# A change to a kernel

A Trainium2 kernel in raw Bass. Each change is traced through the code before it is run; then its result is given, and at the end why.

## The inputs

From the reference program:

~~~python
D_MODEL = 1024
BATCH = 1
SEQ = 512
DEPTH = 1
CHUNK = 64
MIX_WIDTH = D_MODEL
POOL_WIDTH = MIX_WIDTH // 2
POOL_WINDOWS = (2, 4, 8, 16)
POOL_GROUPS = len(POOL_WINDOWS)
POOL_GROUP_DIM = POOL_WIDTH // POOL_GROUPS
ATTN_WIDTH = MIX_WIDTH - POOL_WIDTH
HEAD_DIM = 64
N_Q_HEADS = ATTN_WIDTH // HEAD_DIM
N_KV_HEADS = 2
GQA_GROUP = N_Q_HEADS // N_KV_HEADS
KV_WIDTH = N_KV_HEADS * HEAD_DIM
WINDOW = 128
WINDOW_CHUNKS = max(1, int(round(WINDOW / CHUNK)))
IN_WIDTH = POOL_WIDTH + ATTN_WIDTH + 2 * KV_WIDTH
PEER_HEADS = 8
PEER_NKEYS = 128
PEER_EXPERTS = PEER_NKEYS * PEER_NKEYS
PEER_TOPK = 16
PEER_QDIM = 256
PEER_HALF = PEER_QDIM // 2
PEER_TOKEN_BLOCK = 128
PLE_DIM = 256
LN_EPS = 1e-5
DEEPNORM_ALPHA = (2.0 * DEPTH) ** 0.25
DEEPNORM_BETA = (8.0 * DEPTH) ** -0.25
kernel_name = "hybrid_pool_swa_peer_deepnorm"
_drawn_inputs = setup_inputs
def setup_inputs(seed: int = 0) -> dict:
    key = jax.random.key(seed)
    ks = jax.random.split(key, 24)
    f32 = jnp.float32
    D = D_MODEL
    nrm = lambda k, shape, sc: jax.random.normal(k, shape, f32) * sc
    return {
        "x": nrm(ks[0], (BATCH, SEQ, D), 1.0),
        "p": nrm(ks[1], (DEPTH, BATCH, SEQ, PLE_DIM), 1.0),
        "ln_in_g": 1.0 + nrm(ks[2], (D,), 0.02),
        "ln_in_b": nrm(ks[3], (D,), 0.02),
        "w_in": nrm(ks[4], (DEPTH, D, IN_WIDTH), D ** -0.5),
        "pool_w": nrm(ks[5], (DEPTH, POOL_GROUPS, POOL_GROUP_DIM, POOL_GROUP_DIM), POOL_GROUP_DIM ** -0.5),
        "pool_scale": 1.0 + nrm(ks[6], (DEPTH, POOL_WIDTH), 0.02),
        "attn_sinks": nrm(ks[7], (DEPTH, N_Q_HEADS), 0.5),
        "w_o": nrm(ks[8], (DEPTH, MIX_WIDTH, D), MIX_WIDTH ** -0.5 * DEEPNORM_BETA),
        "ln1_g": 1.0 + nrm(ks[9], (DEPTH, D), 0.02),
        "ln1_b": nrm(ks[10], (DEPTH, D), 0.02),
        "peer_wq": nrm(ks[11], (DEPTH, D, PEER_HEADS * PEER_QDIM), D ** -0.5),
        "peer_subkeys": nrm(ks[12], (DEPTH, PEER_HEADS, 2, PEER_NKEYS, PEER_HALF), PEER_HALF ** -0.5),
        "peer_u": nrm(ks[13], (DEPTH, PEER_EXPERTS, D), D ** -0.5),
        "peer_v": nrm(ks[14], (DEPTH, PEER_EXPERTS, D), DEEPNORM_BETA),
        "ple_w": nrm(ks[15], (DEPTH, PLE_DIM, D), PLE_DIM ** -0.5 * DEEPNORM_BETA),
        "ple_gate_w": nrm(ks[16], (DEPTH, D, D), D ** -0.5),
        "ple_gate_b": nrm(ks[17], (DEPTH, D), 0.01),
        "ln2_g": 1.0 + nrm(ks[18], (DEPTH, D), 0.02),
        "ln2_b": nrm(ks[19], (DEPTH, D), 0.02),
    }
def setup_inputs(seed=0):
    import zlib
    import numpy as np
    out = dict(_drawn_inputs(seed))
    spreads = {}
    factors = {'pool_scale': 2.742,
     'attn_sinks': 18.644,
     'ple_gate_b': 57.938,
     'ln2_g': 8.472,
     'ln2_b': 8.285}
    for name, (base, spread) in spreads.items():
        noise = np.random.default_rng([zlib.crc32(name.encode()), seed]).standard_normal(out[name].shape)
        drawn = base * np.exp(spread * noise) if base else spread * noise
        out[name] = __import__('jax').numpy.asarray(drawn.astype(out[name].dtype))
    for name, factor in factors.items():
        out[name] = (out[name] * factor).astype(out[name].dtype)
    return out
~~~

## The kernel

This version passes the check below. Parts that the changes do not touch are left out, as marked.

~~~python
from contextlib import ExitStack
import numpy as np
import concourse.bass as bass
from concourse import mybir
F32 = mybir.dt.float32
F16 = mybir.dt.float16
U32 = mybir.dt.uint32
ALU = mybir.AluOpType
ACT = mybir.ActivationFunctionType
AX = mybir.AxisListType
P = 128
D = 1024
T = 512
TT = T // P
ND = TT - 1
TD = ND * P
KD = D // P
HALF = 512
CHUNK = 64
HD = 64
NCH = T // CHUNK
PAIRS = 4
GROUPS = 4
WINDOWS = (2, 4, 8, 16)
PAD = 16
HEADS = 8
K = 16
NKEY = 128
N_IN, N_O, N_Q, N_G, N_U = 10, 8, 16, 8, 128
COLUMNS = ("k", "v", "q0", "q1", "u0", "q2", "u1", "q3", "u2", "u3")
IN_SBUF = {name: i + 1 for i, name in enumerate(COLUMNS)}
T_IN = 0
T_O = T_IN + N_IN
T_Q = T_O + N_O
T_G = T_Q + N_Q
T_U = T_G + N_G
AREA = 21500
RING = 4
SPLIT_AHEAD = 2
LOAD_AHEAD = 6
S_ACT = 16.0
S_W = 256.0
S_V = 16.0
S_G = 64.0
ALPHA = 2.0 ** 0.25
EPS = 1e-5
NEG = -1e30
LOWEST = -3.0e38
U_TOPK = 24
U_SOFTMAX = 8
U_GATES = TD // 8
POOL_FIRST, POOL_TILES = T_Q + SPLIT_AHEAD, N_Q + N_G + U_TOPK + U_SOFTMAX
U_EARLY = U_TOPK + U_SOFTMAX + U_GATES
N_BOTH = N_U - U_EARLY
T_BOTH = T_U + U_EARLY
T_LATE = T_BOTH + 2 * N_BOTH
N_LATE = U_EARLY
T_ALL = T_LATE + N_LATE
KEPT = 8
STORED = (N_LATE - KEPT) // 4
EIGHTS = N_BOTH // 8
TOK = 32
GCH = TD // TOK
HK = HEADS * K
ROW_RING = 4
EIGHT_DOTS = (20, 20, 20, 20)
EIGHT_SUMS = (24, 24)
assert U_GATES + sum(EIGHT_DOTS) == HK and sum(EIGHT_SUMS) + N_LATE == HK
assert len(EIGHT_DOTS) + len(EIGHT_SUMS) == EIGHTS and N_LATE % 8 == 0
BATCH = 16
VG = 4
FINAL_ORDER = (ND, *range(ND))
POOL_ADDS = ((0, 2), (0, 1, 2), (0, 1, 2))
def norm_order(stage):
    return FINAL_ORDER if stage == 2 else range(TT)
def turn_bank(stage, i):
    return i % 4 if stage else i
def norm_batch(stage, i):
    return 0 if stage == 0 else 1 + TT * (stage - 1) + i
class Tile:
    def __init__(self, c, k=0, it=0):
        self.c, self.k, self.it = c, k, it
        self.n = c + k * it if k else c
        self.slot = c % RING
        self.round = c // RING + (k // RING) * it if k else c // RING
    def plus(self, d):
        return Tile(self.c + d, self.k, self.it)
    @property
    def scale(self):
        is_v = self.c >= T_LATE - 2 or T_BOTH + 3 <= self.c and (self.c - T_BOTH) % 2 == 1
        return S_V if is_v else S_W
class Tally:
    def __init__(self, eng, sem):
        self.eng, self.sem, self.count, self.turns = eng, sem, 0, 0
    def mark(self, instruction):
        instruction.then_inc(self.sem, 1)
        self.count += 1
    def settle(self):
        self.eng.wait_ge(self.sem, self.turns + self.count)
    def link(self, instruction):
        self.mark(instruction)
        self.settle()
def at_least(eng, sem, value):
    if isinstance(value, int) and value <= 0:
        return
    eng.wait_ge(sem, value)
def layer(nc, tiles, u_rows, v_rows, x, ple_in, ple_w, norms, gate_b, small, pool_w, subkeys, alibi, ident, iota_oh, iota_k,
          out):
    gelu_dram = nc.dram_tensor("gelu_scratch", [STORED, P, VG, TD], F32, kind="Internal").ap()
    gates_dram = nc.dram_tensor("gates_scratch", [GCH, P, P, TOK], F32, kind="Internal").ap()
    with ExitStack() as ctx:
        def sb(name, shape, dt=F32):
            return ctx.enter_context(nc.sbuf_tensor(name, shape, dt))
        def sem(name):
            return ctx.enter_context(nc.semaphore(name))
        bank = ctx.enter_context(nc.psum_tensor("bank", [P, 8, HALF], F32))
        raw = sb("raw", [P, RING, D])
        cut = sb("cut", [P, RING, 2, D], F16)
        hn = sb("hn", [P, TT, D])
        hT = sb("hT", [P, 2, KD, T], F16)
        norm_rows = sb("norm_rows", [P, 2, D])
# ... lines 122 to 125 left out
        variance = sb("variance", [P, TT])
        std = sb("std", [P, TT])
        rstd = sb("rstd", [P, TT])
        newton = sb("newton", [P, TT])
        shift = sb("shift", [P, TT])
        pool_scale_s = sb("pool_scale_s", [P, GROUPS])
        small_sb = sb("small_sb", [P, 8 + GROUPS + GROUPS * PAD])
        sink = small_sb[:, 0:8]
        pool_scale = small_sb[:, 8:8 + GROUPS]
        inv_count = small_sb[:, 8 + GROUPS:].rearrange("p (g t) -> p g t", g=GROUPS)
        ident_sb = sb("ident_sb", [P, P])
        iota_oh_sb = sb("iota_oh_sb", [P, NKEY], F16)
        iota_k_sb = sb("iota_k_sb", [P, K * K], F16)
        area = sb("area", [P, AREA])
        taken = [0]
        def part(shape, dt=F32):
            size = int(np.prod(shape)) * (2 if dt == F16 else 4) // 4
            a = area[:, taken[0]:taken[0] + size]
            taken[0] += size
            assert taken[0] <= AREA, taken
            if dt != F32:
                a = a.bitcast(dt)
            names = "abcd"[:len(shape)]
            if len(shape) > 1:
                a = a.rearrange(f"p ({' '.join(names)}) -> p {' '.join(names)}",
                                **{c: s for c, s in zip(names, shape)})
            return a
# ... lines 153 to 191 left out
        staged = part([2, 4, BATCH, 2], F16)
        gelu_out = sb("gelu_out", [P, VG, TD])
        ple_gate = sb("ple_gate", [P, 8, HALF])
        ple_in_sb = gelu_out[:, :, :].rearrange("p s t -> p (s t)")[:, 0:2 * T].rearrange("p (k t) -> p k t", k=2)
        ple_w_sb = ple_gate[:, 0:4, :].rearrange("p (k a) n -> p k (a n)", k=2)
        ple_sb = sb("ple_sb", [P, 8, HALF])
        onehot = ple_gate[:, :, :].rearrange("p a b -> p (a b)").bitcast(F16).rearrange(
            "p (s t n) -> p s t n", s=4, t=BATCH)
        sparse_sum = ple_gate[:, 2 * ND:, :].rearrange("p a n -> p (a n)")
        expert_rows = ple_sb[:, :, :].rearrange("p (s a) n -> p s (a n)", s=ROW_RING)
        expert_f = sb("expert_f", [P, HK])
        expert_id = sb("expert_id", [P, HK], U32)
        dots_now = sb("dots_now", [P, 24])
# ... lines 205 to 212 left out
        assert taken[0] <= picks_at
        taken[0] = 0
        gelu_in = part([2, VG, TD])
        gates_in = part([2, GCH, VG, TOK])
        weight = part([RING, TD])
        weight_cut = part([RING, 2, TD], F16)
        ident_in, consts_in, tables_in, ple_loaded, subkeys_in, norms_in = (sem(n) for n in (
            "ident_in", "consts_in", "tables_in", "ple_loaded", "subkeys_in", "norms_in"))
        x_in = [sem(f"x_in{t}") for t in range(TT)]
        tile_in = [sem(f"tile_in{s}") for s in range(RING)]
        hi_cut, lo_cut, tile_used = sem("hi_cut"), sem("lo_cut"), sem("tile_used")
        raw_scaled = sem("raw_scaled")
        columns_out = sem("columns_out")
        stats_done, rstd_done, norm_done = sem("stats_done"), sem("rstd_done"), sem("norm_done")
        shift_done, centred, rows_scaled = sem("shift_done"), sem("centred"), sem("rows_scaled")
        turned, turned_hi, turned_lo = sem("turned"), sem("turned_hi"), sem("turned_lo")
        pads_zero, v_turned, v_band_done = sem("pads_zero"), sem("v_turned"), sem("v_band_done")
        s_done, s_out, max_done, exp_done, probs_done = (sem(n) for n in (
            "s_done", "s_out", "max_done", "exp_done", "probs_done"))
        probs_turned, probs_T_done, pv_done, o_hi, o_lo = (sem(n) for n in (
            "probs_turned", "probs_T_done", "pv_done", "o_hi", "o_lo"))
        pool_d_done, pool_prod, pool_own, scale_done, y_hi, y_lo = (sem(n) for n in (
            "pool_d_done", "pool_prod", "pool_own", "scale_done", "y_hi", "y_lo"))
# ... lines 236 to 257 left out
        def _(sp):
            def load(t):
                at_least(sp, lo_cut, t.plus(1 - RING).n)
                src = tiles[t.n] if isinstance(t.n, int) else tiles[bass.ds(t.n, 1)].rearrange("a p n -> (a p) n")
                sp.dma_start(raw[:, t.slot, :], src).then_inc(tile_in[t.slot], 16)
            def store_gelu(group, slot, expert):
                sp.wait_ge(columns_out, N_IN + N_Q + 1 + expert)
                dst = gelu_dram[group, :, slot, :] if isinstance(group, int) else \
                    gelu_dram[bass.ds(group, 1), :, slot, :].rearrange("a p t -> (a p) t")
                sp.dma_start(dst, gelu_out[:, slot, :]).then_inc(gelu_stored[slot], 16)
            def load_gates(group, first, parity):
                at_least(sp, weight_done, VG * (group - 1))
                sp.dma_start(gates_in[:, parity],
                             gates_dram[:, :, bass.ds(first, VG), :].rearrange("c p e t -> p c e t")
                             ).then_inc(gates_loaded[parity], 16)
            def load_gelu(group, parity):
                src = gelu_dram[group] if isinstance(group, int) else \
                    gelu_dram[bass.ds(group, 1)].rearrange("a p e t -> (a p) e t")
                sp.dma_start(gelu_in[:, parity], src).then_inc(gelu_loaded[parity], 16)
            def load_norms(stage):
                at_least(sp, norm_done, TT * stage)
                sp.dma_start(norm_rows[:], norms[stage].partition_broadcast(P)).then_inc(norms_in, 16)
            for t in range(TT):
                sp.dma_start(hn[:, t, :], x[t * P:(t + 1) * P, :]).then_inc(x_in[t], 16)
            load_norms(0)
            sp.dma_start(ident_sb[:], ident).then_inc(ident_in, 16)
            load(Tile(0))
            load(Tile(1))
            load(Tile(2))
            sp.dma_start(alibi_sb, alibi).then_inc(consts_in, 16)
            sp.dma_start(small_sb[:], small).then_inc(consts_in, 16)
            sp.dma_start(pool_w_sb, pool_w).then_inc(consts_in, 16)
            load(Tile(3))
            sp.dma_start(ple_in_sb, ple_in).then_inc(ple_loaded, 16)
            sp.dma_start(ple_w_sb, ple_w).then_inc(ple_loaded, 16)
            sp.dma_start(iota_oh_sb[:], iota_oh).then_inc(tables_in, 16)
            sp.dma_start(iota_k_sb[:], iota_k).then_inc(tables_in, 16)
            sp.dma_start(gate_b_row[:], gate_b.partition_broadcast(P)).then_inc(tables_in, 16)
            load_norms(1)
            for n in range(4, T_Q + RING):
                load(Tile(n))
            sp.wait_ge(resid_done, 8)
            sp.dma_start(subkeys_sb, subkeys).then_inc(subkeys_in, 16)
            for n in range(T_Q + RING, T_Q + LOAD_AHEAD):
                load(Tile(n))
            load_norms(2)
            for n in range(T_Q, T_U):
# ... lines 305 to 371 left out
            for i, t in enumerate(FINAL_ORDER):
                sp.wait_ge(final_done, i + 1)
                sp.dma_start(out[t * P:(t + 1) * P, :], hn[:, t, :]).then_inc(stored, 16)
            sp.wait_ge(stored, 16 * TT)
        @block.gpsimd
        def _(pool):
            own = Tally(pool, pool_own)
            def add_b(stage):
                for i in POOL_ADDS[stage]:
                    pool.wait_ge(rows_scaled, TT * stage + i + 1)
                    done, before = (final_done, 0) if stage == 2 else (norm_done, TT * stage)
                    at_least(pool, done, before + i)
                    rows_t = hn[:, norm_order(stage)[i], :]
                    nc.gpsimd.tensor_tensor(rows_t, rows_t, norm_rows[:, 1, :], ALU.add).then_inc(done, 1)
            add_b(0)
            pool.wait_ge(pads_zero, 3)
            pool.wait_ge(consts_in, 16 * 3)
            for g in range(GROUPS):
                pool.wait_ge(columns_out, IN_SBUF[f"u{g}"])
                u = pool_u[:, g, :]
                cur, start, step, bufs = u, 0, 1, [pool_a, pool_b]
                while step < WINDOWS[g]:
                    start += step
# ... lines 395 to 404 left out
                nc.gpsimd.tensor_tensor(pool_d[:, g, :], pool_d[:, g, :], u[:, PAD:],
                                        ALU.subtract).then_inc(pool_d_done, 1)
            add_b(1)
            pool.wait_ge(lo_cut, POOL_FIRST)
            with pool.Fori(0, POOL_TILES // 4) as it:
                for j in range(4):
                    t = Tile(POOL_FIRST + j, 4, it)
                    pool.wait_ge(hi_cut, t.n + 1)
                    pool.wait_ge(tile_used, t.n - RING + 1)
                    nc.gpsimd.tensor_tensor(cut[:, t.slot, 1, :], raw[:, t.slot, :], cut[:, t.slot, 0, :],
                                            ALU.subtract).then_inc(lo_cut, 1)
            pool.wait_ge(ids_done, 1)
            pool.wait_ge(ple_added, ND)
            pool.wait_ge(gated, TT)
            for kind, table in ((0, u_rows), (1, v_rows)):
# ... lines 420 to 427 left out
        def _(pe):
            def ple_products(first):
                for b in (first, first + 1):
                    at_least(pe, ple_out, b - 1)
                    for k in range(2):
                        mm = nc.tensor.matmul(bank[:, 4 + b % 2, :], ple_in_sb[:, k, (b // 2) * P:(b // 2 + 1) * P],
                                              ple_w_sb[:, k, (b % 2) * HALF:(b % 2 + 1) * HALF],
                                              start=(k == 0), stop=(k == 1))
                    mm.then_inc(ple_prod, 1)
            def turn(stage, mine=range(2 * TT)):
                for i in mine:
                    t, kh = i // 2, i % 2
                    pe.wait_ge(norm_done, TT * stage + t + 1)
                    if stage:
                        pe.wait_ge(turned_hi, KD * stage + i - 3)
                        pe.wait_ge(turned_lo, KD * stage + i - 3)
                    for k in range(4):
                        last = nc.tensor.transpose(bank[:, turn_bank(stage, i), k * P:(k + 1) * P],
                                                   hn[:, t, (4 * kh + k) * P:(4 * kh + k + 1) * P], ident_sb[:])
                    last.then_inc(turned, 1)
            def columns(t, index, parity, width=T, first_bank=4):
                pe.wait_ge(lo_cut, t.n + 1)
                at_least(pe, columns_out, index - 1)
                for k in range(KD):
                    w = [cut[:, t.slot, part_, k * P:(k + 1) * P] for part_ in range(2)]
                    dst = bank[:, first_bank + parity, 0:width]
                    nc.tensor.matmul(dst, w[0], hT[:, 0, k, 0:width], start=(k == 0), stop=False)
                    nc.tensor.matmul(dst, w[0], hT[:, 1, k, 0:width], start=False, stop=False)
                    last = nc.tensor.matmul(dst, w[1], hT[:, 0, k, 0:width], start=False, stop=(k == KD - 1))
                last.then_inc(tile_used, 1)
            def tokens(t, lhs, first, last_tile, count=None, token_tiles=TT):
                pe.wait_ge(lo_cut, t.n + 1)
# ... lines 460 to 484 left out
            def values():
                pe.wait_ge(columns_out, 2)
                for c in range(NCH):
                    last = nc.tensor.transpose(bank[:, 6 + c // 4, (c % 4) * P:(c % 4 + 1) * P],
                                               vT[:, c * CHUNK:c * CHUNK + P], ident_sb[:])
                last.then_inc(v_turned, 1)
            def attn_scores(m):
                j, kv = m // 2, m % 2
                pe.wait_ge(columns_out, IN_SBUF[f"q{j}"])
                at_least(pe, s_out, m - 1)
                r = slice(kv * HD, (kv + 1) * HD)
                for c in range(NCH):
                    last = nc.tensor.matmul(
                        bank[(c % 2) * CHUNK:(c % 2 + 1) * CHUNK, m % 2, (c // 2) * P:(c // 2 + 1) * P],
                        qT[r, j, c * CHUNK:(c + 1) * CHUNK], kT[r, c * CHUNK:c * CHUNK + P],
                        start=True, stop=True, skip_group_check=True)
                last.then_inc(s_done, 1)
            def turn_probs(m, pooled=0):
                pe.wait_ge(probs_done, m + 1)
                at_least(pe, probs_T_done, m - 1)
                at_least(pe, y_lo, pooled)
                for t in range(TT):
                    last = nc.tensor.transpose(bank[:, 2 + m % 2, t * P:(t + 1) * P], probs[:, m % 2, t, :],
                                               ident_sb[:])
                last.then_inc(probs_turned, 1)
            def attend(m):
                j, kv = m // 2, m % 2
# ... lines 512 to 515 left out
                for c in range(NCH):
                    last = nc.tensor.matmul(bank[r, 6 + j % 2, c * CHUNK:(c + 1) * CHUNK], v_band[:, c, r],
                                            probs_T[:, m % 2, c * CHUNK:(c + 1) * CHUNK],
                                            start=True, stop=True, skip_group_check=True)
                last.then_inc(pv_done, 1)
            def pool_product(g, turned_m):
                pe.wait_ge(pool_d_done, g + 1)
                pe.wait_ge(probs_T_done, turned_m)
                at_least(pe, y_lo, g - 1)
                nc.tensor.matmul(bank[:, 2 + g % 2, :], pool_w_sb[:, g, :], pool_d[:, g, :],
                                 start=True, stop=True).then_inc(pool_prod, 1)
            pe.wait_ge(ident_in, 16)
            turn(0)
            pe.wait_ge(turned_lo, KD)
            pe.wait_ge(pads_zero, 3)
            pe.wait_ge(consts_in, 16 * 3)
            for n in range(3):
                columns(Tile(n), n, n % 2)
            values()
            attn_scores(0)
            columns(Tile(3), 3, 1)
            attn_scores(1)
            columns(Tile(4), 4, 0)
# ... lines 539 to 599 left out
            def retrieve(it):
                for j in range(4):
                    columns(Tile(T_Q + j, 4, it), N_IN + 4 * it + j, j % 2)
                    if j:
                        key_scores(4 * it + j - 1, j - 1, N_IN + 4 * it + j - 1)
                key_scores(4 * it + 3, 3, N_IN + 4 * it + 3)
# ... lines 606 to 639 left out
            def build_gates(it):
                for s in range(2):
                    for j in range(4):
                        c = U_TOPK + U_SOFTMAX + 4 * s + j
                        columns(Tile(T_U + c, 8, it), u_index + c + 8 * it, j % 2, TD, 6)
                        if j % 2:
                            gate_products(4 * it + 2 * s + j // 2, j // 2)
# ... lines 647 to 669 left out
            def late(e):
                fixed = isinstance(e, int)
                for v in range(8 - RING if fixed else 8):
                    t = Tile(T_LATE + 8 * e + v) if fixed else Tile(T_LATE + v, 8, e)
                    pe.wait_ge(weight_lo, N_BOTH + 8 * e + v + 1)
                    tokens(t, lambda a, v=v: weight_cut[:, v % RING, a, :], False, False, None, ND)
# ... lines 676 to 681 left out
        def _(act):
            def split_hi(t):
                act.wait_ge(tile_in[t.slot], 16 * (t.round + 1))
                at_least(act, tile_used, t.n - RING + 1)
                nc.scalar.activation(cut[:, t.slot, 0, :], raw[:, t.slot, :], ACT.Copy,
                                     scale=t.scale).then_inc(hi_cut, 1)
            def scale_and_split_hi(t):
                act.wait_ge(tile_in[t.slot], 16 * (t.round + 1))
                nc.scalar.activation(raw[:, t.slot, :], raw[:, t.slot, :], ACT.Copy,
                                     scale=S_W).then_inc(raw_scaled, 1)
                act.wait_ge(raw_scaled, t.n - POOL_FIRST + 1)
                act.wait_ge(tile_used, t.n - RING + 1)
                nc.scalar.activation(cut[:, t.slot, 0, :], raw[:, t.slot, :], ACT.Copy).then_inc(hi_cut, 1)
            def take_ple(first):
                for b in (first, first + 1):
                    act.wait_ge(ple_prod, b + 1)
                    nc.scalar.activation(ple_sb[:, b, :], bank[:, 4 + b % 2, :], ACT.Copy).then_inc(ple_out, 1)
            def turn_hi(stage, mine=range(2 * TT)):
                for i in mine:
                    t, kh = i // 2, i % 2
                    act.wait_ge(turned, KD * stage + i + 1)
                    nc.scalar.activation(hT[:, 0, 4 * kh:4 * kh + 4, t * P:(t + 1) * P],
                                         bank[:, turn_bank(stage, i), :].rearrange("p (k t) -> p k t", k=4), ACT.Copy,
                                         scale=S_ACT).then_inc(turned_hi, 1)
            def take(n, dst):
                act.wait_ge(tile_used, n + 1)
                nc.scalar.activation(dst, bank[:, 4 + n % 2, :], ACT.Copy,
                                     scale=1 / (S_W * S_ACT)).then_inc(columns_out, 1)
            def exponentials(m):
                act.wait_ge(max_done, m + 1)
                for t in range(TT):
                    nc.scalar.activation(probs[:, m % 2, t, :], probs[:, m % 2, t, :], ACT.Exp,
                                         bias=neg_max[:, m % 2, t:t + 1],
                                         accum_out=row_sum[:, m % 2, t:t + 1])
                nc.scalar.activation(sink_exp[:, m % 2, :], neg_max[:, m % 2, :], ACT.Exp,
                                     bias=sink[:, m:m + 1]).then_inc(exp_done, 1)
            def take_probs_T(m):
                act.wait_ge(probs_turned, m + 1)
                at_least(act, pv_done, m - 1)
                nc.scalar.activation(probs_T[:, m % 2, :], bank[:, 2 + m % 2, :], ACT.Copy).then_inc(probs_T_done, 1)
            def take_o(j):
                act.wait_ge(pv_done, 2 * j + 2)
                nc.scalar.activation(mixT[:, 0, j, :], bank[:, 6 + j % 2, :], ACT.Copy,
                                     scale=S_ACT).then_inc(o_hi, 1)
            def roots(stage, i=None):
                order = norm_order(stage)
                mine = range(TT) if i is None else (i,)
                cols = slice(0, TT) if i is None else slice(order[i], order[i] + 1)
                n = norm_batch(stage, i)
                act.wait_ge(stats_done, n + 1)
                nc.scalar.activation(std[:, cols], variance[:, cols], ACT.Sqrt).then_inc(rstd_done, 1)
                act.wait_ge(shift_done, n + 1)
                for m in mine:
                    t = order[m]
                    nc.scalar.activation(hn[:, t, :], hn[:, t, :], ACT.Identity, bias=shift[:, t:t + 1],
                                         scale=rstd[:, t:t + 1]).then_inc(centred, 1)
            def take_y(g):
                act.wait_ge(pool_prod, g + 1)
                act.wait_ge(scale_done, 1)
                nc.scalar.activation(mixT[:, 0, PAIRS + g, :], bank[:, 2 + g % 2, :], ACT.Copy,
                                     scale=pool_scale_s[:, g:g + 1]).then_inc(y_hi, 1)
            roots(0)
            split_hi(Tile(0))
            split_hi(Tile(1))
            turn_hi(0)
            act.wait_ge(pads_zero, 3)
            act.wait_ge(consts_in, 16 * 3)
            split_hi(Tile(2))
            take(0, kT[:, CHUNK:])
            split_hi(Tile(3))
            take(1, vT[:, CHUNK:])
            split_hi(Tile(4))
            take(2, qT[:, 0, :])
            act.wait_ge(v_turned, 1)
            for c in range(2):
                nc.scalar.activation(v_band[:, 4 * c:4 * c + 4, :],
                                     bank[:, 6 + c, :].rearrange("p (a b) -> p a b", a=4),
                                     ACT.Copy).then_inc(v_band_done, 1)
            split_hi(Tile(5))
            exponentials(0)
# ... lines 762 to 813 left out
            def take_scores(hp, j):
                act.wait_ge(scores_done, hp + 1)
                dst = scores[:, hp, :] if isinstance(hp, int) else \
                    scores[:, bass.ds(hp, 1), :].rearrange("p a n -> p (a n)")
                nc.scalar.activation(dst, bank[:, 6 + j % 2, :], ACT.Copy).then_inc(scores_out, 1)
# ... lines 819 to 897 left out
            def weight_high(i, slot, last_use):
                act.wait_ge(weight_done, i + 1)
                if last_use is not None:
                    act.wait_ge(tile_used, last_use + 1)
                nc.scalar.activation(weight_cut[:, slot, 0, :], weight[:, slot, :], ACT.Copy).then_inc(weight_hi, 1)
# ... lines 903 to 906 left out
            def v_tile(i):
                if isinstance(i, int) and i >= N_BOTH - 2:
                    return T_LATE + i - N_BOTH
                return T_BOTH + 3 + 2 * i
# ... lines 911 to 934 left out
            def late(e):
                fixed = isinstance(e, int)
                for v in range(8):
                    t = Tile(T_LATE + 8 * e + v) if fixed else Tile(T_LATE + v, 8, e)
                    if not fixed or t.n + SPLIT_AHEAD < T_ALL:
                        split_hi(t.plus(SPLIT_AHEAD))
                        weight_high(N_BOTH + 8 * e + v + 2, (v + 2) % RING, T_LATE + 8 * e + v + 2 - RING)
# ... lines 942 to 947 left out
        def _(dve):
            own = Tally(dve, dve_own)
            def split_lo(t):
                dve.wait_ge(hi_cut, t.n + 1)
                at_least(dve, tile_used, t.n - RING + 1)
                nc.vector.scalar_tensor_tensor(out=cut[:, t.slot, 1, :], in0=raw[:, t.slot, :], scalar=t.scale,
                                               in1=cut[:, t.slot, 0, :], op0=ALU.mult,
                                               op1=ALU.subtract).then_inc(lo_cut, 1)
            def turn_lo(stage):
                for i in range(2 * TT):
                    t, kh = i // 2, i % 2
                    dve.wait_ge(turned_hi, KD * stage + i + 1)
                    nc.vector.scalar_tensor_tensor(
                        out=hT[:, 1, 4 * kh:4 * kh + 4, t * P:(t + 1) * P],
                        in0=bank[:, turn_bank(stage, i), :].rearrange("p (k t) -> p k t", k=4), scalar=S_ACT,
                        in1=hT[:, 0, 4 * kh:4 * kh + 4, t * P:(t + 1) * P], op0=ALU.mult,
                        op1=ALU.subtract).then_inc(turned_lo, 1)
            def layer_norm(stage, i):
                t = norm_order(stage)[i]
                dve.wait_ge(centred, TT * stage + i + 1)
                dve.wait_ge(norms_in, 16 * (stage + 1))
                nc.vector.tensor_tensor(hn[:, t, :], hn[:, t, :], norm_rows[:, 0, :],
                                        ALU.mult).then_inc(rows_scaled, 1)
            def add_b(stage, i):
                t = norm_order(stage)[i]
                dve.wait_ge(rows_scaled, TT * stage + i + 1)
                done, before = (final_done, 0) if stage == 2 else (norm_done, TT * stage)
                at_least(dve, done, before + i)
                nc.vector.tensor_tensor(hn[:, t, :], hn[:, t, :], norm_rows[:, 1, :], ALU.add).then_inc(done, 1)
            def row_stats(t):
                for h in range(2):
                    own.mark(nc.vector.bn_stats(stats[:, t, 6 * h:6 * h + 6], hn[:, t, h * HALF:(h + 1) * HALF]))
            def row_moments(stage, eps, i=None):
                mine = range(TT) if i is None else (norm_order(stage)[i],)
                cols = slice(mine[0], mine[-1] + 1)
                own.settle()
                for t in mine:
                    own.mark(nc.vector.bn_aggr(moments[:, t, :], stats[:, t, :]))
                own.settle()
                nc.vector.tensor_scalar(variance[:, cols], moments[:, cols, 1], eps, None,
                                        ALU.add).then_inc(stats_done, 1)
                dve.wait_ge(rstd_done, norm_batch(stage, i) + 1)
                r, n = rstd[:, cols], newton[:, cols]
                own.link(nc.vector.reciprocal(r, std[:, cols]))
                own.link(nc.vector.tensor_tensor(n, r, r, ALU.mult))
                own.link(nc.vector.tensor_tensor(n, n, variance[:, cols], ALU.mult))
                own.link(nc.vector.tensor_scalar(n, n, -0.5, 1.5, ALU.mult, ALU.add))
                own.link(nc.vector.tensor_tensor(r, r, n, ALU.mult))
                nc.vector.scalar_tensor_tensor(out=shift[:, cols], in0=moments[:, cols, 0], scalar=-1.0, in1=r,
                                               op0=ALU.mult, op1=ALU.mult).then_inc(shift_done, 1)
# ... lines 998 to 1010 left out
            def normalise(m):
                dve.wait_ge(exp_done, m + 1)
                own.link(nc.vector.tensor_tensor(denom[:, m % 2, :], row_sum[:, m % 2, :], sink_exp[:, m % 2, :],
                                                 ALU.add))
                own.link(nc.vector.reciprocal(inv_den[:, m % 2, :], denom[:, m % 2, :]))
                nc.vector.tensor_tensor(probs[:, m % 2], probs[:, m % 2],
                                        inv_den[:, m % 2, :].unsqueeze(2).to_broadcast([P, TT, P]),
                                        ALU.mult).then_inc(probs_done, 1)
            def take_o(j):
                dve.wait_ge(o_hi, j + 1)
                nc.vector.scalar_tensor_tensor(out=mixT[:, 1, j, :], in0=bank[:, 6 + j % 2, :], scalar=S_ACT,
                                               in1=mixT[:, 0, j, :], op0=ALU.mult,
                                               op1=ALU.subtract).then_inc(o_lo, 1)
            def take_y(g):
                dve.wait_ge(y_hi, g + 1)
                nc.vector.scalar_tensor_tensor(out=mixT[:, 1, PAIRS + g, :], in0=bank[:, 2 + g % 2, :],
                                               scalar=pool_scale_s[:, g:g + 1], in1=mixT[:, 0, PAIRS + g, :],
                                               op0=ALU.mult, op1=ALU.subtract).then_inc(y_lo, 1)
            nc.vector.memset(kT[:, 0:CHUNK], 0.0).then_inc(pads_zero, 1)
            nc.vector.memset(vT[:, 0:CHUNK], 0.0).then_inc(pads_zero, 1)
            nc.vector.memset(pool_u[:, :, 0:PAD], 0.0).then_inc(pads_zero, 1)
            dve.wait_ge(pads_zero, 3)
            for t in range(TT):
                dve.wait_ge(x_in[t], 16)
                row_stats(t)
            row_moments(0, EPS)
            for i in range(TT):
                layer_norm(0, i)
            for i in (1, 3):
                add_b(0, i)
            split_lo(Tile(0))
            split_lo(Tile(1))
            turn_lo(0)
            split_lo(Tile(2))
            dve.wait_ge(consts_in, 16 * 3)
            nc.vector.tensor_scalar(pool_scale_s[:], pool_scale, S_ACT, None, ALU.mult).then_inc(scale_done, 1)
            dve.wait_ge(scale_done, 1)
            split_lo(Tile(3))
            split_lo(Tile(4))
            mask_and_max(0)
            split_lo(Tile(5))
# ... lines 1052 to 1083 left out
                split_lo(Tile(n))
            for t in range(TT):
                if t < TT - 1:
                    dve.wait_ge(mix_done, t + 1)
                else:
                    dve.wait_ge(tile_used, T_Q)
                for h in range(2):
                    rows_b = hn[:, t, h * HALF:(h + 1) * HALF]
                    nc.vector.scalar_tensor_tensor(out=rows_b, in0=bank[:, 2 * t + h, :],
                                                   scalar=1 / (S_W * S_ACT * ALPHA), in1=rows_b, op0=ALU.mult,
                                                   op1=ALU.add).then_inc(resid_done, 1)
                dve.wait_ge(resid_done, 2 * t + 2)
                row_stats(t)
# ... lines 1097 to 1102 left out
            for n in range(T_Q, T_Q + SPLIT_AHEAD):
                split_lo(Tile(n))
            def top16(values, index, source, spare):
                rows_n = source.shape[1]
                def settle():
                    own.settle()
                    own.mark(nc.vector.memset(word[:], 0.0))
# ... lines 1110 to 1156 left out
            def top_k(head):
                dve.wait_ge(scores_out, 2 * head + 2)
                top16(top_v.rearrange("p s t k -> p (s t) k"), top_i.rearrange("p s t k -> p (s t) k"),
                      scores[:, 2 * head:2 * head + 2, :].rearrange("p s (t n) -> p (s t) n", t=TT), replaced)
                add_sides()
                top16(sum_v, sum_i, sums, sums_rep)
                pick(head)
            GATES_OWN = 25
# ... lines 1165 to 1174 left out
            def add_gate_b(tt):
                dve.wait_ge(gate_lin, 2 * tt + 2)
                gate_t = ple_gate[:, 2 * tt:2 * tt + 2, :].rearrange("p a n -> p (a n)")
                nc.vector.tensor_tensor(gate_t, gate_t, gate_b_row[:], ALU.add).then_inc(gate_biased, 1)
# ... lines 1179 to 1206 left out
            def dot(j, g_round):
                dve.wait_ge(rows_in[j % ROW_RING], 16 * (g_round + 1))
                own.settle()
                own.mark(nc.vector.memset(word[:], 0.0))
                slot = expert_rows[:, j % ROW_RING, :]
                nc.vector.tensor_tensor_reduce(slot, slot, hn[:, ND, :], 1.0, 0.0, ALU.mult, ALU.add,
                                               dots_now[:, j:j + 1]).then_inc(rows_used, 1)
            def keep_dots(first, count):
                dve.wait_ge(rows_used, first + count)
                own.link(nc.vector.tensor_copy(dots[:, bass.ds(first, count)], dots_now[:, 0:count]))
# ... lines 1217 to 1246 left out
            def build_gates_loop(it):
                own.turns, own.count = GATES_OWN * (it - 1), before
                build_gates(it, False)
                keep_dots(8 * it, 8)
                assert own.count - before == GATES_OWN, own.count - before
# ... lines 1252 to 1254 left out
            def make_weight(i, slot, parity, rounds, values, ready, target):
                dve.wait_ge(gates_loaded[parity], 16 * (rounds + 1))
                dve.wait_ge(ready, target)
                at_least(dve, weight_lo, i - RING + 1)
                nc.vector.tensor_tensor(
                    weight[:, slot, :].rearrange("p (c t) -> p c t", t=TOK),
                    values.rearrange("p (c t) -> p c t", t=TOK),
                    gates_in[:, parity, :, slot, :], ALU.mult).then_inc(weight_done, 1)
            def make_both(e, q):
                i = 8 * e + q
                make_weight(i, q % RING, (q // 4) % 2, e + q // 8, gelu_out[:, q % VG, :], columns_out,
                            N_IN + N_Q + U_EARLY + i + 1)
# ... lines 1267 to 1274 left out
            def weight_low(i, slot):
                dve.wait_ge(weight_hi, i + 1)
                nc.vector.tensor_tensor(weight_cut[:, slot, 1, :], weight[:, slot, :], weight_cut[:, slot, 0, :],
                                        ALU.subtract).then_inc(weight_lo, 1)
            def weights_now(first, count):
                dve.wait_ge(rows_used, HK + first)
                own.link(nc.vector.tensor_copy(sparse_w_now[:, 0:count], sparse_w[:, bass.ds(first, count)]))
            def add_row(j, a, a_round):
                dve.wait_ge(rows_in[j % ROW_RING], 16 * (HK // ROW_RING + a_round + 1))
                dve.wait_ge(rows_used, HK + a)
                nc.vector.scalar_tensor_tensor(out=sparse_sum, in0=expert_rows[:, j % ROW_RING, :],
                                               scalar=sparse_w_now[:, j:j + 1], in1=sparse_sum,
                                               op0=ALU.mult, op1=ALU.add).then_inc(rows_used, 1)
# ... lines 1288 to 1321 left out
            def both_dots(e, first, count):
                both(e, lambda j: dot(j, first // ROW_RING + j // ROW_RING), count)
                keep_dots(first, count)
            def both_sums(e, first, count):
                weights_now(first, count)
                both(e, lambda j: add_row(j, first + j, first // ROW_RING + j // ROW_RING), count)
# ... lines 1328 to 1387 left out
def _tables():
# ... lines 1389 to 1392 left out
    alibi = np.tile(-slopes[None, :, None] * dist[:, None, :], (2, 1, 1)).astype(np.float32)
    counts = np.stack([1.0 / np.minimum(np.arange(1, PAD + 1), w) for w in WINDOWS]).astype(np.float32)
    counts = np.broadcast_to(counts.reshape(1, -1), (P, GROUPS * PAD))
    onehot = np.broadcast_to(np.arange(NKEY, dtype=np.float16)[None, :], (P, NKEY))
    keys = np.broadcast_to(np.repeat(np.arange(K, dtype=np.float16), K)[None, :], (P, K * K))
    return alibi, counts, np.eye(P, dtype=np.float32), onehot, keys
def kernel(x, p, ln_in_g, ln_in_b, w_in, pool_w, pool_scale, attn_sinks, w_o, ln1_g, ln1_b, peer_wq,
# ... lines 1400 to 1402 left out
    alibi, counts, ident, onehot, keys = _tables()
# ... lines 1404 to 1419 left out
    turns = np.stack([u[U_EARLY + 2:], v[U_EARLY:-2]], axis=1).reshape(-1, P, D)
    tiles = np.concatenate([by_columns(w_in, N_IN), by_rows(w_o), by_columns(a(peer_wq)[0], N_Q),
                            by_rows(a(ple_gate_w)[0]), u[:U_EARLY + 2], turns, v[-2:], v[:U_EARLY]])
    order = [m // 2 + 4 * (m % 2) for m in range(8)]
    small = np.concatenate([
        np.broadcast_to(a(attn_sinks)[0][order][None, :], (P, 8)),
        a(pool_scale)[0].reshape(GROUPS, P).T, counts], axis=1)
    arrays = {
        "tiles": c(tiles),
        "u_rows": c(a(peer_u)[0]),
        "v_rows": c(a(peer_v)[0]),
        "x": c(a(x).reshape(T, D)),
        "ple_in": c(a(p).reshape(T, 2, P).transpose(2, 1, 0)),
# ... lines 1433 to 1445 left out
    args = [nc.dram_tensor(f"{n}_dram", v_.shape, mybir.dt.from_np(v_.dtype), kind="ExternalInput").ap()
            for n, v_ in arrays.items()]
    out = nc.dram_tensor("out_dram", [T, D], F32, kind="ExternalOutput").ap()
# ... lines 1449 to 1452 left out
~~~

## The check

Each version is built for the chip and then run in the instruction-level simulator with its race detector on. The run must end, and the outputs must be finite and agree with the reference within bounds. A version can fail by a data race, a semaphore race, a deadlock, NaN or inf, wrong values, a read of memory that it has not written, or a refusal by the build. The simulator fills memory that was never written with NaN and refuses most reads of bytes that still belong to an earlier tile. The race detector takes semaphore waits and drains, with what follows from them, as order. Queue order serves between TensorE's matmuls and transposes, except in the row-tile case below; on another engine it does not order a compute instruction's write after an earlier compute instruction's read, whatever the distance. It also counts as data races, when nothing orders them, two engines on one PSUM bank and 32-partition quadrant, reads included; two matmuls from different row tiles of one tiling mode into one bank and quadrant; and two Pool instructions in which different Q7 cores both read or both write the same 16 partitions, the cores being counted from each operand's start partition. A wait on an engine's compute instruction covers its earlier compute instructions. Most reads of SBUF or PSUM bytes last written under another tensor's name are refused, padding included.

## Change 1, to the kernel above

~~~diff
--- before.py
+++ after.py
@@ -70,11 +70,11 @@
 BATCH = 16
 VG = 4
 FINAL_ORDER = (ND, *range(ND))
-POOL_ADDS = ((0, 2), (0, 1, 2), (0, 1, 2))
+POOL_ADDS = ((), (0, 1, 2), (0, 1, 2))
 def norm_order(stage):
     return FINAL_ORDER if stage == 2 else range(TT)
 def turn_bank(stage, i):
-    return i % 4 if stage else i
+    return i % 4 if stage else (0, 1, 2, 3, 5, 6, 7, 0)[i]
 def norm_batch(stage, i):
     return 0 if stage == 0 else 1 + TT * (stage - 1) + i
 class Tile:
@@ -129,10 +129,11 @@
         newton = sb("newton", [P, TT])
         shift = sb("shift", [P, TT])
         pool_scale_s = sb("pool_scale_s", [P, GROUPS])
-        small_sb = sb("small_sb", [P, 8 + GROUPS + GROUPS * PAD])
+        small_sb = sb("small_sb", [P, 8 + GROUPS + GROUPS * PAD + 2 * KD])
         sink = small_sb[:, 0:8]
         pool_scale = small_sb[:, 8:8 + GROUPS]
-        inv_count = small_sb[:, 8 + GROUPS:].rearrange("p (g t) -> p g t", g=GROUPS)
+        inv_count = small_sb[:, 8 + GROUPS:8 + GROUPS + GROUPS * PAD].rearrange("p (g t) -> p g t", g=GROUPS)
+        gain_cols = small_sb[:, 8 + GROUPS + GROUPS * PAD:].rearrange("p (w k) -> p w k", w=2)
         ident_sb = sb("ident_sb", [P, P])
         iota_oh_sb = sb("iota_oh_sb", [P, NKEY], F16)
         iota_k_sb = sb("iota_k_sb", [P, K * K], F16)
@@ -195,6 +196,7 @@
         ple_in_sb = gelu_out[:, :, :].rearrange("p s t -> p (s t)")[:, 0:2 * T].rearrange("p (k t) -> p k t", k=2)
         ple_w_sb = ple_gate[:, 0:4, :].rearrange("p (k a) n -> p k (a n)", k=2)
         ple_sb = sb("ple_sb", [P, 8, HALF])
+        x_turned = ple_sb
         onehot = ple_gate[:, :, :].rearrange("p a b -> p (a b)").bitcast(F16).rearrange(
             "p (s t n) -> p s t n", s=4, t=BATCH)
         sparse_sum = ple_gate[:, 2 * ND:, :].rearrange("p a n -> p (a n)")
@@ -216,8 +218,8 @@
         gates_in = part([2, GCH, VG, TOK])
         weight = part([RING, TD])
         weight_cut = part([RING, 2, TD], F16)
-        ident_in, consts_in, tables_in, ple_loaded, subkeys_in, norms_in = (sem(n) for n in (
-            "ident_in", "consts_in", "tables_in", "ple_loaded", "subkeys_in", "norms_in"))
+        ident_in, small_in, consts_in, tables_in, ple_loaded, subkeys_in, norms_in = (sem(n) for n in (
+            "ident_in", "small_in", "consts_in", "tables_in", "ple_loaded", "subkeys_in", "norms_in"))
         x_in = [sem(f"x_in{t}") for t in range(TT)]
         tile_in = [sem(f"tile_in{s}") for s in range(RING)]
         hi_cut, lo_cut, tile_used = sem("hi_cut"), sem("lo_cut"), sem("tile_used")
@@ -226,6 +228,7 @@
         stats_done, rstd_done, norm_done = sem("stats_done"), sem("rstd_done"), sem("norm_done")
         shift_done, centred, rows_scaled = sem("shift_done"), sem("centred"), sem("rows_scaled")
         turned, turned_hi, turned_lo = sem("turned"), sem("turned_hi"), sem("turned_lo")
+        gained_by_dve, gained_by_act = sem("gained_by_dve"), sem("gained_by_act")
         pads_zero, v_turned, v_band_done = sem("pads_zero"), sem("v_turned"), sem("v_band_done")
         s_done, s_out, max_done, exp_done, probs_done = (sem(n) for n in (
             "s_done", "s_out", "max_done", "exp_done", "probs_done"))
@@ -279,22 +282,23 @@
                 sp.dma_start(norm_rows[:], norms[stage].partition_broadcast(P)).then_inc(norms_in, 16)
             for t in range(TT):
                 sp.dma_start(hn[:, t, :], x[t * P:(t + 1) * P, :]).then_inc(x_in[t], 16)
-            load_norms(0)
             sp.dma_start(ident_sb[:], ident).then_inc(ident_in, 16)
+            sp.dma_start(small_sb[:], small).then_inc(small_in, 16)
             load(Tile(0))
             load(Tile(1))
             load(Tile(2))
             sp.dma_start(alibi_sb, alibi).then_inc(consts_in, 16)
-            sp.dma_start(small_sb[:], small).then_inc(consts_in, 16)
             sp.dma_start(pool_w_sb, pool_w).then_inc(consts_in, 16)
             load(Tile(3))
+            load_norms(0)
             sp.dma_start(ple_in_sb, ple_in).then_inc(ple_loaded, 16)
             sp.dma_start(ple_w_sb, ple_w).then_inc(ple_loaded, 16)
             sp.dma_start(iota_oh_sb[:], iota_oh).then_inc(tables_in, 16)
             sp.dma_start(iota_k_sb[:], iota_k).then_inc(tables_in, 16)
             sp.dma_start(gate_b_row[:], gate_b.partition_broadcast(P)).then_inc(tables_in, 16)
-            load_norms(1)
             for n in range(4, T_Q + RING):
+                if n == T_O + 4:
+                    load_norms(1)
                 load(Tile(n))
             sp.wait_ge(resid_done, 8)
             sp.dma_start(subkeys_sb, subkeys).then_inc(subkeys_in, 16)
@@ -383,9 +387,14 @@
                     at_least(pool, done, before + i)
                     rows_t = hn[:, norm_order(stage)[i], :]
                     nc.gpsimd.tensor_tensor(rows_t, rows_t, norm_rows[:, 1, :], ALU.add).then_inc(done, 1)
-            add_b(0)
+            pool.wait_ge(norms_in, 16)
+            pool.wait_ge(turned_lo, KD)
+            for t in range(TT):
+                nc.gpsimd.tensor_tensor(hn[:, t, :], hn[:, t, :], norm_rows[:, 0, :], ALU.mult).then_inc(rows_scaled, 1)
+                pool.wait_ge(rows_scaled, t + 1)
+                nc.gpsimd.tensor_tensor(hn[:, t, :], hn[:, t, :], norm_rows[:, 1, :], ALU.add).then_inc(norm_done, 1)
             pool.wait_ge(pads_zero, 3)
-            pool.wait_ge(consts_in, 16 * 3)
+            pool.wait_ge(consts_in, 16 * 2)
             for g in range(GROUPS):
                 pool.wait_ge(columns_out, IN_SBUF[f"u{g}"])
                 u = pool_u[:, g, :]
@@ -445,10 +454,21 @@
                         last = nc.tensor.transpose(bank[:, turn_bank(stage, i), k * P:(k + 1) * P],
                                                    hn[:, t, (4 * kh + k) * P:(4 * kh + k + 1) * P], ident_sb[:])
                     last.then_inc(turned, 1)
-            def columns(t, index, parity, width=T, first_bank=4):
+            def turn_columns():
+                pe.wait_ge(centred, TT)
+                for k in range(KD):
+                    if k == KD - 1:
+                        pe.wait_ge(gained_by_dve, 1)
+                    for t in range(TT):
+                        last = nc.tensor.transpose(bank[:, turn_bank(0, k), t * P:(t + 1) * P],
+                                                   hn[:, t, k * P:(k + 1) * P], ident_sb[:])
+                    last.then_inc(turned, 1)
+            def columns(t, index, parity, width=T, first_bank=4, as_turned=False):
                 pe.wait_ge(lo_cut, t.n + 1)
                 at_least(pe, columns_out, index - 1)
                 for k in range(KD):
+                    if as_turned:
+                        pe.wait_ge(turned_lo, k + 1)
                     w = [cut[:, t.slot, part_, k * P:(k + 1) * P] for part_ in range(2)]
                     dst = bank[:, first_bank + parity, 0:width]
                     nc.tensor.matmul(dst, w[0], hT[:, 0, k, 0:width], start=(k == 0), stop=False)
@@ -525,11 +545,12 @@
                 nc.tensor.matmul(bank[:, 2 + g % 2, :], pool_w_sb[:, g, :], pool_d[:, g, :],
                                  start=True, stop=True).then_inc(pool_prod, 1)
             pe.wait_ge(ident_in, 16)
-            turn(0)
-            pe.wait_ge(turned_lo, KD)
+            turn_columns()
+            columns(Tile(0), 0, 0, as_turned=True)
             pe.wait_ge(pads_zero, 3)
-            pe.wait_ge(consts_in, 16 * 3)
-            for n in range(3):
+            pe.wait_ge(consts_in, 16 * 2)
+            pe.wait_ge(small_in, 16)
+            for n in range(1, 3):
                 columns(Tile(n), n, n % 2)
             values()
             attn_scores(0)
@@ -731,7 +752,7 @@
                 act.wait_ge(stats_done, n + 1)
                 nc.scalar.activation(std[:, cols], variance[:, cols], ACT.Sqrt).then_inc(rstd_done, 1)
                 act.wait_ge(shift_done, n + 1)
-                for m in mine:
+                for m in mine if stage else range(2):
                     t = order[m]
                     nc.scalar.activation(hn[:, t, :], hn[:, t, :], ACT.Identity, bias=shift[:, t:t + 1],
                                          scale=rstd[:, t:t + 1]).then_inc(centred, 1)
@@ -740,12 +761,32 @@
                 act.wait_ge(scale_done, 1)
                 nc.scalar.activation(mixT[:, 0, PAIRS + g, :], bank[:, 2 + g % 2, :], ACT.Copy,
                                      scale=pool_scale_s[:, g:g + 1]).then_inc(y_hi, 1)
+            def gain(k):
+                act.wait_ge(turned, k + 1)
+                nc.scalar.activation(x_turned[:, k, :], bank[:, turn_bank(0, k), :], ACT.Identity,
+                                     bias=gain_cols[:, 1, k:k + 1],
+                                     scale=gain_cols[:, 0, k:k + 1]).then_inc(gained_by_act, 1)
+            def gained_hi(k):
+                act.wait_ge(gained_by_act if k % 2 else gained_by_dve, k // 2 + 1)
+                nc.scalar.activation(hT[:, 0, k, :], x_turned[:, k, :], ACT.Copy, scale=S_ACT).then_inc(turned_hi, 1)
             roots(0)
             split_hi(Tile(0))
+            act.wait_ge(small_in, 16)
+            gain(1)
+            gained_hi(0)
+            gain(3)
+            gained_hi(1)
+            gained_hi(2)
+            gain(5)
+            gained_hi(3)
+            gained_hi(4)
+            gain(7)
+            gained_hi(5)
+            gained_hi(6)
+            gained_hi(7)
             split_hi(Tile(1))
-            turn_hi(0)
             act.wait_ge(pads_zero, 3)
-            act.wait_ge(consts_in, 16 * 3)
+            act.wait_ge(consts_in, 16 * 2)
             split_hi(Tile(2))
             take(0, kT[:, CHUNK:])
             split_hi(Tile(3))
@@ -1034,15 +1075,35 @@
                 dve.wait_ge(x_in[t], 16)
                 row_stats(t)
             row_moments(0, EPS)
-            for i in range(TT):
-                layer_norm(0, i)
-            for i in (1, 3):
-                add_b(0, i)
+            dve.wait_ge(shift_done, 1)
+            for t in range(2, TT):
+                nc.vector.tensor_scalar(hn[:, t, :], hn[:, t, :], rstd[:, t:t + 1], shift[:, t:t + 1], ALU.mult,
+                                        ALU.add).then_inc(centred, 1)
             split_lo(Tile(0))
+            def gain(k):
+                dve.wait_ge(turned, k + 1)
+                nc.vector.tensor_scalar(x_turned[:, k, :], bank[:, turn_bank(0, k), :], gain_cols[:, 0, k:k + 1],
+                                        gain_cols[:, 1, k:k + 1], ALU.mult, ALU.add).then_inc(gained_by_dve, 1)
+            def gained_lo(k):
+                dve.wait_ge(turned_hi, k + 1)
+                nc.vector.scalar_tensor_tensor(out=hT[:, 1, k, :], in0=x_turned[:, k, :], scalar=S_ACT,
+                                               in1=hT[:, 0, k, :], op0=ALU.mult, op1=ALU.subtract).then_inc(turned_lo, 1)
+            dve.wait_ge(small_in, 16)
+            gain(0)
+            gain(2)
+            gained_lo(0)
+            gained_lo(1)
+            gain(4)
+            gained_lo(2)
+            gained_lo(3)
+            gain(6)
+            gained_lo(4)
+            gained_lo(5)
+            gained_lo(6)
+            gained_lo(7)
             split_lo(Tile(1))
-            turn_lo(0)
             split_lo(Tile(2))
-            dve.wait_ge(consts_in, 16 * 3)
+            dve.wait_ge(consts_in, 16 * 2)
             nc.vector.tensor_scalar(pool_scale_s[:], pool_scale, S_ACT, None, ALU.mult).then_inc(scale_done, 1)
             dve.wait_ge(scale_done, 1)
             split_lo(Tile(3))
@@ -1087,6 +1148,7 @@
                     dve.wait_ge(mix_done, t + 1)
                 else:
                     dve.wait_ge(tile_used, T_Q)
+                dve.wait_ge(norm_done, t + 1)
                 for h in range(2):
                     rows_b = hn[:, t, h * HALF:(h + 1) * HALF]
                     nc.vector.scalar_tensor_tensor(out=rows_b, in0=bank[:, 2 * t + h, :],
@@ -1423,7 +1485,7 @@
     order = [m // 2 + 4 * (m % 2) for m in range(8)]
     small = np.concatenate([
         np.broadcast_to(a(attn_sinks)[0][order][None, :], (P, 8)),
-        a(pool_scale)[0].reshape(GROUPS, P).T, counts], axis=1)
+        a(pool_scale)[0].reshape(GROUPS, P).T, counts, a(ln_in_g).reshape(KD, P).T, a(ln_in_b).reshape(KD, P).T], axis=1)
     arrays = {
         "tiles": c(tiles),
         "u_rows": c(a(peer_u)[0]),
~~~

### Trace

**Step 1. Hunks in order.**
- `POOL_ADDS[0]` becomes empty. `turn_bank(0, i)` maps to banks 0,1,2,3,5,6,7,0.
- `small_sb` grows by 16 floats. `inv_count` gets an upper bound; `gain_cols` is the tail, [P, 2, 8].
- `x_turned = ple_sb`, [P, 8, 512] fp32.
- New semaphores: `small_in`, `gained_by_dve`, `gained_by_act`.
- SP: `small` moves to `small_in`; `consts_in` keeps two DMAs; `load_norms(0)` goes after tile 3; `load_norms(1)` goes before tile 14.
- Pool: stage 0 gain and bias on `hn`, after `turned_lo` 8.
- PE: `turn_columns`, and `columns(..., as_turned=True)` for tile 0.
- ACT: centring only for rows 0 and 1; `gain` and `gained_hi`.
- DVE: centring for rows 2 and 3; `gain` and `gained_lo`; a `norm_done` wait in the residual loop.
- Host: `small` gains `ln_in_g` and `ln_in_b` columns.

**Step 2. Centring.** Is `hn` overwritten while `bn_stats` reads it? Each `bn_stats` is marked on `own`, and `row_moments` settles before `bn_aggr`. DVE then waits `shift_done` 1, and `rstd` was finished by `own.link`. ACT waits `shift_done` 1 too. Rows 0,1 (ACT) and 2,3 (DVE) are disjoint. The expression `mine if stage else range(2)` gives 0,1. `centred` reaches 2+2=4 = TT, and PE waits for the full 4, so the mix of increments is harmless. Stage 1 waits start at 5, as before.

**Step 3. Transposes and banks.** For k=0 PE writes bank 0 with `hn[:, t, 0:128]` at columns t*128, t=0..3: 512 fp32, one bank. k=4 goes to bank 5, k=5 to 6, k=6 to 7. k=7 reuses bank 0 after `gained_by_dve` 1, which is `gain(0)`, bank 0's only reader. DVE reads banks 0,2,5,7 (k=0,2,4,6), each after `turned` k+1. ACT reads 1,3,6,0 (k=1,3,5,7). No two engines meet in a bank.

`columns(Tile(0))` writes bank 4, outside that set. Can `columns(Tile(1))` hit bank 5 under `gain(4)`, since `columns_out` 0 is no wait? Tile 0's k=7 matmul waited for `turned_lo` 8. DVE's eighth `turned_lo` follows `gain(4)` and `gain(6)`, and needed `turned_hi` 8, hence `gained_by_act` 4. All PSUM reads are over by then, which also clears `values()` on 6,7 and `attn_scores` on 0,1.

**Step 4. The ACT–DVE handshake, by hand.** ACT: gain1 (`turned` 2), hi0 (`gained_by_dve` 1), gain3, hi1 (`gained_by_act` 1), hi2 (dve 2), gain5, hi3 (act 2), hi4 (dve 3), gain7, hi5 (act 3), hi6 (dve 4), hi7 (act 4). DVE: gain0, gain2, lo0 (`turned_hi` 1), lo1 (2), gain4, lo2 (3), lo3 (4), gain6, lo4 to lo7 (5 to 8).

A cycle? hi2 needs gain2, which precedes lo0. hi4 needs gain4, behind lo1; lo1 needs hi1, already earlier on ACT. hi6 needs gain6, behind lo3; lo3 needs hi3, earlier. gain7 needs PE's k=7, needing only gain0. PE needs no `turned_lo` while transposing. Every wait points backwards.

Same-engine read after write: ACT's hi1 reads `x_turned[:, 1]` behind its own `gained_by_act` wait. DVE's lo0 reads its own gain0 result through ACT's `turned_hi` 1, itself after `gained_by_dve` 1. The race detector needs such a wait or an explicit drain; the wait is there.

**Step 5. Values.** `reshape(KD, P).T` puts g[k*128+p] at (p,k). `small` has 8+4+64+8+8 columns, equal to `8 + GROUPS + GROUPS * PAD + 2 * KD`; w=0 is gain, w=1 bias. A transposed bank has feature k*128+p on partition p, so the pointer scalars fit. hi is fp16(16y), and lo is 16y minus hi, the former split. Tokens stand at t*128 in `hT[:, 0, k, :]`, the former layout. The PSUM input, [P,1] SBUF scalars and fp32 SBUF output are legal for both engines.

**Step 6. Who waits for `small_sb`?** ACT and DVE wait `small_in` 16 before their gains, covering `sink` and `pool_scale`. Pool reads `inv_count` (user line left out) with only `consts_in` 32. Unordered? Pool first waited `turned_lo` 8; those increments come from DVE after its `small_in` wait, so the landed DMA is carried transitively. The four printed `16 * 3` waits all became `16 * 2`; alibi and `pool_w` supply 32. No other use of the constant is printed.

**Step 7. `x_turned` over `ple_sb`.** Could `take_ple` overwrite it early? ACT there waits `ple_prod`. PE's calls are not printed, but the printed prefix up to `columns(Tile(4))` has none, so they lie behind tile 0's `turned_lo` 8, when the last reader is finished. It is the same tensor handle, and every k is written before it is read. The ple DMAs target other buffers.

**Step 8. Pool's rewrite of `hn`.** `turned_lo` 8 implies `turned` 8, so PE has finished reading. `norms_in` 16 comes from `load_norms(0)`, with no wait in front. Each add waits `rows_scaled` t+1 behind its multiply. Can Pool's wait for 4 be met by DVE's stage 1 multiply instead? That needs the finished output projection, whose `mixT` inputs include the pooled groups. `pool_d_done` is issued by Pool after stage 0, and a wait on it covers earlier Pool instructions. `y_hi` and `y_lo` then follow `pool_product`. DVE's stage 1 increments are therefore later.

`norm_done` reaches 4. SP's `load_norms(1)` waits for 4, when Pool has finished reading `norm_rows`; stage 1 increments need `norms_in` 32, so they cannot supply it. That wait sits at n=14, inside range(4, 22), and Pool's stage 0 needs nothing beyond tile 0, so no loop forms.

**Step 9. Residual.** DVE reads and writes `hn[:, t]` after `norm_done` t+1, Pool's own add for that row. PE's `turn(1)` still waits 5 and up. `turned`, `turned_hi` and `turned_lo` all end stage 0 at 8, as `KD * stage` assumes.

**Step 10. Tile splits.** `hi_cut` and `lo_cut` stay in tile order. `split_lo(Tile(0))` precedes `gain(0)` on DVE and needs `split_hi(Tile(0))`, which ACT issues right after `roots(0)`; PE's `lo_cut` 1 is met. Tile 1 follows the eight pairs on both engines. ACT's `take(0)` waits `tile_used` 1, which PE reaches without tile 2. `own` counts are untouched, because the removed calls used other semaphores. SBUF grows 64 bytes per partition; the total cannot be formed.

**Step 11. Weighing.** No printed line leaves an access unordered or a count short. The left-out segments could hide another `consts_in` wait, but none is shown. The riskiest access is PE's reuse of bank 5 by `columns(Tile(1))`; `pe.wait_ge(turned_lo, k + 1)` at k=7 in tile 0 closes it. Next is Pool's `inv_count` read, closed by `pool.wait_ge(turned_lo, KD)`. The forecast is that the version passes.

Verdict before the run: it passes the check (chance of passing: 88 in 100).

### Result

The version passed the check. It also gave the right result on a Trainium2 chip.

## Why change 1 passed

A near version deadlocked:

~~~text
DeadlockException: Deadlock detected!
simulate(): machine quiescent with 23 timeline(s) still parked — deadlock:
  Core 0: ACT waits for DVE, DVE waits for ACT.
  The program has branches, so an instruction said to be still to come may never run.
  Core 0: ACT is stuck at I-6248 (Activation, kernel.py:755): stats_done (Sem120) is 3 and must be >= 4. DVE I-7965 (TensorScalarPtr, kernel.py:1030) would add 1, but comes 8 instructions after I-7953, where DVE is stuck; 5 more instructions would add to it.
[cut]
~~~

From that version to this one:

~~~diff
--- before.py
+++ after.py
@@ -230,5 +230,4 @@
         turned, turned_hi, turned_lo = sem("turned"), sem("turned_hi"), sem("turned_lo")
         gained_by_dve, gained_by_act = sem("gained_by_dve"), sem("gained_by_act")
-        centred_by_dve = sem("centred_by_dve")
         pads_zero, v_turned, v_band_done = sem("pads_zero"), sem("v_turned"), sem("v_band_done")
         s_done, s_out, max_done, exp_done, probs_done = (sem(n) for n in (
@@ -457,6 +456,5 @@
                     last.then_inc(turned, 1)
             def turn_columns():
-                pe.wait_ge(centred, 2)
-                pe.wait_ge(centred_by_dve, 2)
+                pe.wait_ge(centred, TT)
                 for k in range(KD):
                     if k == KD - 1:
@@ -1081,5 +1079,5 @@
             for t in range(2, TT):
                 nc.vector.tensor_scalar(hn[:, t, :], hn[:, t, :], rstd[:, t:t + 1], shift[:, t:t + 1], ALU.mult,
-                                        ALU.add).then_inc(centred_by_dve, 1)
+                                        ALU.add).then_inc(centred, 1)
             split_lo(Tile(0))
             def gain(k):
~~~

`centred` is a running count over all stages. `layer_norm` waits `dve.wait_ge(centred, TT * stage + i + 1)`, so stage 1 starts at 5 and assumes that stage 0 left exactly 4. Change 1 splits stage 0's centring: ACT does `range(2)`, DVE does `range(2, TT)`. The total stays 4 only because the DVE instructions also end in `.then_inc(centred, 1)`. `pe.wait_ge(centred, TT)` asks for the full 4, so either order of the two engines' increments serves.

In the near version the DVE increments went to `centred_by_dve`. PE's two waits for 2 were met, but `centred` left stage 0 at 2. In stage 1, ACT's `roots` centres the first two rows and brings it to 4. The first `layer_norm` needs 5. The fifth increment needs ACT's third row, `norm_batch(1, 2)` = 3, hence `stats_done` of at least 4, which DVE gives only later. The message shows that state: `stats_done` is 3 and must be at least 4, and the DVE instruction that would raise it stands 8 after the one where DVE is stuck. That DVE is stuck at the `centred` wait is likely; the message does not name its semaphore. The deciding rule comes from the code: the offset `TT * stage`.

The trace in hindsight. The forecast was right. Step 2 decided it: "`centred` reaches 2+2=4 = TT" and "Stage 1 waits start at 5", the count that the near version broke. Step 11 ranked the bank 5 reuse as riskiest and did not return to this count. The pass settles the doubts over `inv_count` (step 6), `x_turned` (step 7) and Pool's rewrite of `hn` (step 8) for the checker. Step 7 rested on left-out `take_ple` and `ple_products` calls, step 8 on left-out output projection lines, and step 6 on the left-out user of `inv_count`. The chip run gave the right result once, which does not prove each ordering.

To carry over. When a change moves part of a stage's work to another engine, recount each cumulative semaphore at the end of that stage against the offset, here `TT * stage`, that later stages add to their waits. Meeting the new consumer's own wait is not enough.
